# A change to a kernel

A Trainium2 kernel in Tile. Each change is traced through the code before it is run; then its result is given, and at the end why.

## The inputs

From the reference program:

~~~python
D_MODEL = 1024
BATCH = 1
SEQ = 256
DEPTH = 2
CHUNK = 64
EPS = 1e-6
GM_WIDTH = 1024
GM_GROUPS = 4
GM_BLOCK = 128
MLA_HEADS = 8
MLA_NOPE = 128
MLA_ROPE = 64
MLA_VDIM = 128
MLA_QK_DIM = MLA_NOPE + MLA_ROPE
MLA_Q_RANK = 384
MLA_KV_RANK = 256
MLA_WIDTH = MLA_HEADS * MLA_VDIM
ROPE_THETA = 10000.0
Q_BLOCK = 128
LRU_WIDTH = 1280
LRU_BLOCKS = 16
LRU_BW = LRU_WIDTH // LRU_BLOCKS
LRU_C = 8.0
CONV_W = 4
IN_SIZES = (GM_WIDTH, GM_WIDTH, GM_WIDTH, MLA_Q_RANK, MLA_KV_RANK, MLA_ROPE, MLA_WIDTH,
            LRU_WIDTH, LRU_WIDTH, D_MODEL, D_MODEL, D_MODEL)
N_IN = sum(IN_SIZES)
kernel_name = "hybrid_gmlp_mla_rglru_chunk_causal"
_drawn_inputs = setup_inputs
def setup_inputs(seed: int = 0) -> dict:
    key = jax.random.key(seed)
    ks = iter(jax.random.split(key, 32))
    L, D = DEPTH, D_MODEL
    def nrm(shape, scale):
        return jax.random.normal(next(ks), shape, jnp.float32) * scale
    def gain(shape):
        return 1.0 + nrm(shape, 0.02)
    a_init = jax.random.uniform(next(ks), (L, LRU_WIDTH), jnp.float32, 0.9, 0.999)
    s = a_init ** (1.0 / LRU_C)
    lam = jnp.log(s) - jnp.log1p(-s)
    return {
        "x": nrm((BATCH, SEQ, D), 1.0),
        "pre_norm_g": gain((L, D)),
        "w_in": nrm((L, D, N_IN), D ** -0.5),
        "gm_ln_g": gain((L, GM_WIDTH)),
        "gm_ln_b": nrm((L, GM_WIDTH), 0.02),
        "gm_ws": nrm((L, GM_GROUPS, GM_BLOCK, GM_BLOCK), GM_BLOCK ** -0.5),
        "gm_bs": 1.0 + nrm((L, GM_GROUPS, GM_BLOCK), 0.02),
        "mla_q_norm_g": gain((L, MLA_Q_RANK)),
        "mla_w_uq": nrm((L, MLA_Q_RANK, MLA_HEADS * MLA_QK_DIM), MLA_Q_RANK ** -0.5),
        "mla_kv_norm_g": gain((L, MLA_KV_RANK)),
        "mla_w_ukv": nrm((L, MLA_KV_RANK, MLA_HEADS * (MLA_NOPE + MLA_VDIM)), MLA_KV_RANK ** -0.5),
        "lru_conv_w": nrm((L, CONV_W, LRU_WIDTH), CONV_W ** -0.5),
        "lru_conv_b": nrm((L, LRU_WIDTH), 0.01),
        "lru_w_a": nrm((L, LRU_BLOCKS, LRU_BW, LRU_BW), LRU_BW ** -0.5),
        "lru_b_a": nrm((L, LRU_WIDTH), 0.01),
        "lru_w_x": nrm((L, LRU_BLOCKS, LRU_BW, LRU_BW), LRU_BW ** -0.5),
        "lru_b_x": nrm((L, LRU_WIDTH), 0.01),
        "lru_lambda": lam,
        "w_proj_a": nrm((L, GM_WIDTH, D), GM_WIDTH ** -0.5),
        "w_proj_b": nrm((L, MLA_WIDTH, D), MLA_WIDTH ** -0.5),
        "w_proj_c": nrm((L, LRU_WIDTH, D), LRU_WIDTH ** -0.5),
        "w_out": nrm((L, D, D), D ** -0.5),
        "post_norm_g": gain((L, D)),
    }
def setup_inputs(seed=0):
    import zlib
    import numpy as np
    out = dict(_drawn_inputs(seed))
    spreads = {}
    factors = {'gm_ln_g': 4.635,
     'gm_ln_b': 4.27,
     'gm_bs': 4.147,
     'mla_q_norm_g': 8.0,
     'mla_kv_norm_g': 8.0,
     'lru_b_a': 64.0,
     'lru_b_x': 64.0,
     'post_norm_g': 2.696,
     'lru_conv_b': 3.193}
    for name, (base, spread) in spreads.items():
        noise = np.random.default_rng([zlib.crc32(name.encode()), seed]).standard_normal(out[name].shape)
        drawn = base * np.exp(spread * noise) if base else spread * noise
        out[name] = __import__('jax').numpy.asarray(drawn.astype(out[name].dtype))
    for name, factor in factors.items():
        out[name] = (out[name] * factor).astype(out[name].dtype)
    return out
~~~

## The kernel

This version passes the check below. Parts that the changes do not touch are left out, as marked.

~~~python
from contextlib import ExitStack
import concourse.bass as bass
from concourse import mybir
from concourse._compat import with_exitstack
from concourse.masks import make_identity
F32 = mybir.dt.float32
F32R = mybir.dt.float32r
AF = mybir.ActivationFunctionType
ALU = mybir.AluOpType
AX = mybir.AxisListType
P = 128
L = 2
D = 1024
S = 256
NT = 2
EPS = 1e-6
KT = D // P
CW = 256
C_U, C_V, C_ZA, C_CQ, C_ZB, C_XC, C_ZC, C_GA, C_GB, C_GC = (
    0, 1024, 2048, 3072, 3776, 4800, 6080, 7360, 8384, 9408,
)
COLS = {"u": C_U, "v": C_V, "za": C_ZA, "zb": C_ZB, "xc": C_XC, "zc": C_ZC, "ga": C_GA, "gb": C_GB, "gc": C_GC}
QR, KVR = 384, 256
H, HN, HR, HV = 8, 128, 64, 128
W = 1280
NB, BW = 16, 80
GT = 5
CWID = 4
R_Q, R_KV, R_LG, R_LB, R_CW, R_CB, R_LAM, R_BA, R_BX, R_N = 0, 3, 5, 13, 21, 61, 71, 81, 97, 113
GB8, K1 = 8, 48
K2 = BW - K1
W2 = GB8 * BW
SLOT_W = 1296
ORDER = (
    ("wl", 0), ("xc", 0), ("turn", 0), ("xc", 1), ("conv", 0), ("uq", 0), ("conv", 1), ("xc", 2), ("ukv", 0),
    ("conv", 2), ("ukv", 1), ("decay", 0), ("ws", 0), ("xc", 3), ("uq", 1), ("attend", 0), ("shift", 0),
    ("uq", 2), ("v", 0),
    ("attend", 1), ("xc", 4), ("conv", 3), ("v", 1), ("conv", 4), ("uq", 3), ("attend", 2), ("split", 0),
    ("v", 2), ("v", 3), ("attend", 3), ("split", 1), ("norm", 0), ("u", 0), ("attend", 4),
    ("za", 0), ("u", 1), ("za", 1), ("attend", 5), ("u", 2), ("stack", 0), ("za", 2), ("u", 3), ("za", 3),
    ("la", 0), ("lx", 0), ("ga", 0), ("pa", 0), ("in", 0), ("stack", 1), ("ga", 1), ("r1", 0), ("pa", 1), ("la", 1), ("r2", 0),
    ("r3", 0), ("ga", 2), ("pa", 2), ("zb", 0), ("lx", 1), ("ga", 3), ("zb", 1), ("gb", 0), ("zb", 2), ("in", 1),
    ("zb", 3), ("r1", 1), ("pa", 3), ("pb", 0), ("r2", 1), ("gb", 1), ("pb", 1), ("r3", 1), ("zc", 0),
    ("gb", 2), ("pb", 2), ("zc", 1), ("zc", 2), ("zc", 3), ("zc", 4), ("gc", 0), ("pc", 0), ("gc", 1),
    ("gc", 2), ("pc", 1), ("gc", 3), ("pc", 2), ("rows", 0), ("pc", 3), ("gb", 3), ("pb", 3),
)
LATE = {"ga": 1, "gb": 1, "lx": 1, "pa": 1, "ukv": 1, "uq": 3, "v": 1, "xc": 1}
class Chunk:
    def __init__(self, kt, cols, src=None, lru=None, kind=None):
        self.kt, self.cols, self.src, self.lru, self.kind = kt, cols, src, lru, kind
    def part(self, which, k, c0, c1):
        if self.kind == "halves":
            return which[k // 4][:, k % 4, c0:c1]
        return which[:, k, c0:c1]
    def h(self, k, c0, c1):
        return self.part(self.hi, k, c0, c1)
    def l(self, k, c0, c1):
        return self.part(self.lo, k, c0, c1)
@with_exitstack
def tile_trunk(ctx: ExitStack, tc, I, out):
    nc = tc.nc
    const = ctx.enter_context(tc.tile_pool(name="const", bufs=1))
    wp = ctx.enter_context(tc.tile_pool(name="wp", bufs=1))
    sp = ctx.enter_context(tc.tile_pool(name="sp", bufs=16))
    tp = ctx.enter_context(tc.tile_pool(name="tp", bufs=1))
    sm = ctx.enter_context(tc.tile_pool(name="sm", bufs=2))
    dp = ctx.enter_context(tc.tile_pool(name="dp", bufs=1, space=bass.MemoryType.DRAM))
    psm = ctx.enter_context(tc.tile_pool(name="psm", bufs=1, space=bass.MemoryType.PSUM))
    n_ = [0]
    def nm(s):
        n_[0] += 1
        return f"{s}_{n_[0]}"
    def slot(s, shape, dt=F32):
        n = 1
        for v in shape:
            n *= v
        t = sp.tile([P, SLOT_W], dt, tag="slot", name=nm(s))
        v = t[:, :n]
        if len(shape) == 2:
            v = v.rearrange("p (a b) -> p a b", b=shape[1])
        return v
    def ring(pool, s, n, shape, dt=F32):
        bufs = [pool.tile(shape, dt, tag=f"{s}{i}", name=f"{s}{i}") for i in range(n)]
        turn = [0]
        def take(_=None):
            turn[0] += 1
            return bufs[(turn[0] - 1) % n]
        return take
    tmp = ring(tp, "t", 8, [P, 512])
    bank = ring(psm, "mm", 5, [P, 512])
    aux = ring(psm, "aux", 3, [P, 512])
    raw_ = ring(wp, "raw", 3, [P, 2048])
    pairs = [
        tuple(wp.tile([P, 2048], F32R, tag=f"{s}{i}", name=f"{s}{i}") for s in ("whi", "wlo")) for i in range(3)
    ]
    def small(s, n=1):
        return sm.tile([P, 16], F32, tag=s, name=nm(s))[:, :n]
    def f(x):
        return x.bitcast(F32)
    def v2(x, b):
        return x.rearrange("p (a b) -> p a b", b=b)
    mm = nc.tensor.matmul
    act = nc.scalar.activation
    V = nc.vector
    G = nc.gpsimd
    chunks = []
    def win(l, c0):
        return lambda: I["w_in"][l, :, c0 : c0 + CW].rearrange("(k p) c -> p k c", p=P)
    def proj(name, l, r0, nk, c0, n):
        return lambda: I[name][l, r0 : r0 + nk * P, c0 : c0 + n].rearrange("(k p) c -> p k c", p=P)
    ids = {}
    def add(key, c):
        ids[key] = len(chunks)
        chunks.append(c)
    for l in range(L):
        for j in range(4):
            c0, n = ((C_CQ, QR), (C_CQ + QR, KVR + HR))[j // 2]
            kind = "slot" if l and j == 3 else None
            add((l, "c", j), Chunk(4, n, proj("w_in", l, j % 2 * 4 * P, 4, c0, n), kind=kind))
        for key, j in ORDER:
            if key in COLS:
                c = Chunk(KT, CW, win(l, COLS[key] + j * CW))
            elif key == "uq":
                c = Chunk(3, 384, proj("mla_w_uq", l, 0, 3, j * 384, 384), kind="heads")
            elif key == "ukv":
                c = Chunk(2, 1024, proj("mla_w_ukv", l, 0, 2, j * 1024, 1024))
            elif key in ("la", "lx"):
                c = Chunk(GB8, 2 * BW, lru=("lru_w_" + key[1], l, j))
            elif key in ("pa", "pb", "pc"):
                c = Chunk(KT, CW, proj("w_proj_" + key[1], l, 0, KT, j * CW, CW))
            else:
                continue
            add((l, key, j), c)
            if key == "pc" and j % 2 == 0:
                add((l, "pd", j // 2), Chunk(2, 512, proj("w_proj_c", l, D, 2, j * CW, 512), kind="slot"))
        for j in (0, 2, 1, 3):
            add((l, "o", j), Chunk(KT, CW, proj("w_out", l, 0, KT, j * CW, CW), kind="halves" if j == 3 else None))
    state = {"dma": 0, "split": 0, "halves": False}
    def load(c, parts=1, mid=None):
        n = c.kt * c.cols
        c.raw = raw_()
        if c.lru is None:
            raw, src, m = v2(c.raw[:, :n], c.cols), c.src(), c.kt // parts
            for i in range(parts):
                nc.sync.dma_start(raw[:, i * m : (i + 1) * m], src[:, i * m : (i + 1) * m])
                if i == 0 and mid:
                    mid()
            return
        name, l, g = c.lru
        w = I[name][l, g * GB8 : (g + 1) * GB8].rearrange("b r c -> r b c")
        r1, r2 = (v2(c.raw[:, i * W2 : (i + 1) * W2], BW) for i in range(2))
        nc.sync.dma_start(r1[:BW], w)
        nc.sync.dma_start(r1[BW:], w[:K1])
        nc.sync.dma_start(r2[64 : BW + K2], w[64 - K2 :])
    def split(c, parts=1, mid=None):
        n = c.kt * c.cols
        if c.kind == "halves":
            c.hi, c.lo = [], []
            for i in range(2):
                src = v2(c.raw[:, i * 1024 : (i + 1) * 1024], CW)
                hi, lo = slot("whs", (4, CW), F32R), slot("wls", (4, CW), F32R)
                act(hi, src, AF.Copy)
                V.tensor_tensor(lo, src, f(hi), ALU.subtract)
                c.hi.append(hi)
                c.lo.append(lo)
            return
        if c.kind == "slot":
            hi, lo = slot("whs", (n,), F32R), slot("wls", (n,), F32R)
        else:
            c.pair = pairs.pop(0)
            hi, lo = c.pair
        c.hi, c.lo = v2(hi[:, :n], c.cols), v2(lo[:, :n], c.cols)
        if c.kind == "heads":
            raw = c.raw[:, :n].rearrange("p (k h r) -> p k h r", h=2, r=HN + HR)
            for a, b, o in ((0, HN, 0), (HN, HN + HR, 2 * HN)):
                w = b - a
                src = raw[:, :, :, a:b]
                h4, l4 = (v[:, :, o : o + 2 * w].rearrange("p k (h r) -> p k h r", r=w) for v in (c.hi, c.lo))
                act(h4, src, AF.Copy)
                V.tensor_tensor(l4, src, f(h4), ALU.subtract)
            return
        if c.lru:
            raw, r2 = c.raw[:, :W2], c.raw[64 : BW + K2, W2 : 2 * W2]
            act(hi[:, :W2], raw, AF.Copy)
            act(lo[64 : BW + K2, :W2], r2, AF.Copy)
            V.tensor_tensor(lo[:BW, :W2], raw[:BW], f(hi[:BW, :W2]), ALU.subtract)
            return
        for i in range(parts):
            w = slice(i * n // parts, (i + 1) * n // parts)
            act(hi[:, w], c.raw[:, w], AF.Copy)
            V.tensor_tensor(lo[:, w], c.raw[:, w], f(hi[:, w]), ALU.subtract)
            if i == 0 and mid:
                mid()
    def loads_to(i):
        while state["dma"] <= min(i, len(chunks) - 1):
            load(chunks[state["dma"]])
            state["dma"] += 1
    def pump(most=3, **how):
        while state["split"] < len(chunks) and most:
            c = chunks[state["split"]]
            if c.kind == "halves":
                if not state["halves"]:
                    return
            elif c.kind != "slot" and not pairs:
                return
            split(c, **how)
            how.pop("mid", None)
            state["split"] += 1
            most -= 1
            loads_to(state["split"] + 2)
    def get(*key):
        assert ids[key] < state["split"], key
        return chunks[ids[key]]
    def done(c, **how):
        pairs.append(c.pair)
        pump(**how)
    def fin(c, key, stage, **how):
        if LATE.get(key, 0) == stage:
            done(c, **how)
    def mm3(ps, lh, ll, rh, rl, start, stop):
        mm(ps, lh, rh, start=start, stop=False)
        mm(ps, lh, rl, start=False, stop=False)
        mm(ps, ll, rh, start=False, stop=stop)
    ident = const.tile([P, P], F32, name="ident")
    ones = const.tile([P, P], F32, name="ones")
    mhalf = const.tile([P, 2], F32, name="mhalf")
    cosT = const.tile([P, S], F32, name="cosT")
    sinT = const.tile([P, S], F32, name="sinT")
    cosK = const.tile([P, NT, 64], F32, name="cosK")
    sinK = const.tile([P, NT, 64], F32, name="sinK")
    krt = [const.tile([P, S], F32, name=f"krt{i}") for i in range(2)]
    hT = [const.tile([P, NT, KT, P], F32R, name=f"hT{i}") for i in range(2)]
    X = const.tile([P, NT, D], F32, name="X")
    def layer_consts(l, rows):
        G.memset(rows[64:R_N], 0.0)
        for name, r0, n in (
            ("mla_q_norm_g", R_Q, 3), ("mla_kv_norm_g", R_KV, 2), ("gm_ln_g", R_LG, 8), ("gm_ln_b", R_LB, 8),
            ("lru_conv_b", R_CB, 10), ("lru_lambda", R_LAM, 10),
        ):
            nc.sync.dma_start(rows[r0 : r0 + n], I[name][l].rearrange("(t p) -> t p", p=P))
        nc.sync.dma_start(rows[R_CW : R_CW + 40], I["lru_conv_w"][l].rearrange("w (t p) -> (w t) p", p=P))
        for name, r0 in (("lru_b_a", R_BA), ("lru_b_x", R_BX)):
            nc.sync.dma_start(rows[r0 : r0 + NB, :BW], I[name][l].rearrange("(b p) -> b p", p=BW))
        return {"rows": rows}
    def layer_gate_load(l, c):
        wsn = v2(tmp(), P)
        nc.sync.dma_start(wsn, I["gm_ws"][l].rearrange("g i j -> i g j"))
        bsb = const.tile([P, 512], F32, tag="bsb", name=nm("bsb"))
        nc.sync.dma_start(bsb, I["gm_bs"][l].rearrange("(o g) i -> o (g i)", o=1).to_broadcast([P, 512]))
        c["wsn"], c["bsb"] = wsn, bsb
    def layer_consts2(c):
        pt = const.tile([P, R_N], F32, tag="pt", name=nm("pt"))
        ps = aux("ptp")
        nc.tensor.transpose(ps[:, :R_N], c["rows"][:R_N], ident[:R_N, :R_N])
        V.tensor_copy(pt, ps[:, :R_N])
        c["pt"] = pt
    def layer_gate(c):
        ps = aux("wst")
        for g in range(4):
            nc.tensor.transpose(ps[:, g * P : (g + 1) * P], c["wsn"][:, g], ident)
        wst = const.tile([P, 512], F32, tag="wst", name=nm("wst"))
        act(wst, ps, AF.Copy)
        V.memset(v2(wst, P)[64:128, :, 0:64], 0.0)
        c["wst"] = wst
    def layer_decay(c):
        pt = c["pt"]
        lam = pt[:, R_LAM : R_LAM + 10]
        w = tmp("sp")
        neg, e, t, t2, p = (w[:, 16 * i : 16 * i + 10] for i in range(5))
# ... lines 270 to 282 left out
        sT = const.tile([P, 10], F32, tag="sT", name=nm("sT"))
        sA = const.tile([P, 10], F32, tag="sA", name=nm("sA"))
# ... lines 285 to 288 left out
    def row_bcast(name, l):
        t = slot(name, (D,))
        nc.sync.dma_start(t, I[name][l : l + 1].to_broadcast([P, D]))
        return t
    def sums(n):
        ss = small("ssq", n + 1)
        G.memset(ss[:, n : n + 1], EPS)
        return ss
    def rsqrt_sum(ss):
        r = small("rstd", 1)
        V.tensor_reduce(r, ss, axis=AX.X, op=ALU.add)
        G.tensor_tensor(r, r, mhalf[:, :1], ALU.pow)
        return r
    def mean_square(src, at):
        junk = tmp()
        act(junk[:, : src.shape[-1]], src, AF.Square, scale=D**-0.5, accum_out=at)
    def pre_norm(t, gains):
        ss = sums(2)
        for b in range(2):
            mean_square(X[:, t, b * 512 : (b + 1) * 512], ss[:, b : b + 1])
        r = rsqrt_sum(ss)
        h = slot("h", (D,))
        for b in range(2):
            cs = slice(b * 512, (b + 1) * 512)
            V.scalar_tensor_tensor(h[:, cs], X[:, t, cs], r, gains[b], ALU.mult, ALU.mult)
        return h
    def pre_transpose(t, h, take):
        for b in range(2):
            ps = take()
            for k in range(4):
                c0 = (b * 4 + k) * P
                nc.tensor.transpose(ps[:, k * P : (k + 1) * P], h[:, c0 : c0 + P], ident)
            hi = hT[0][:, t, b * 4 : b * 4 + 4]
            lo = hT[1][:, t, b * 4 : b * 4 + 4]
            act(hi, v2(ps, P), AF.Copy)
            V.tensor_tensor(lo, v2(ps, P), f(hi), ALU.subtract)
    def tok_mm(ps, c, t):
        for k in range(KT):
            lh, ll = hT[0][:, t, k], hT[1][:, t, k]
            rh, rl = c.h(k, 0, CW), c.l(k, 0, CW)
            mm(ps, lh, rh, start=k == 0, stop=False)
            mm(ps, lh, rl, start=False, stop=False)
            mm(ps, ll, rh, start=False, stop=k == KT - 1)
    def ch_mm(ps, c, seq=None):
        seq = seq or [(c, k, 0, hT[0][:, :, k], hT[1][:, :, k]) for k in range(KT)]
        for j in range(2):
            o = ps[:, j * S : (j + 1) * S]
            for i, (cc, k, c0, rh, rl) in enumerate(seq):
                a, b = c0 + j * P, c0 + (j + 1) * P
                oo = o if len(rh.shape) == 2 else v2(o, P)
                mm3(oo, cc.h(k, a, b), cc.l(k, a, b), rh, rl, i == 0, i == len(seq) - 1)
    def copy(e, o, i):
        if e == "A":
            act(o, i, AF.Copy)
        else:
            (V if e == "V" else G).tensor_copy(o, i)
    def split_act(hi, lo, src):
        act(hi, src, AF.Copy)
        V.tensor_tensor(lo, src, f(hi), ALU.subtract)
    with tc.manual_schedule():
# ... lines 349 to 365 left out
        def warm(n):
            for _ in range(n):
                mm(aux()[:, :P], ones, ones, start=True, stop=True)
        g0 = small("g0", KT)
        def first_norm(t):
            ss = sums(2)
            mean_square(X[:, t, :512], ss[:, 0:1])
            x = X[:, t, 512:]
            V.scalar_tensor_tensor(tmp(), x, 1.0 / D, x, ALU.mult, ALU.mult, accum_out=ss[:, 1:2])
            return rsqrt_sum(ss)
        def diagonal(r):
            d = tmp()[:, :P]
            V.tensor_scalar(d, ident, r, None, ALU.mult)
            return d
# ... lines 380 to 395 left out
        ps = aux()
# ... lines 397 to 399 left out
        def second_norm():
            r = first_norm(1)
            first_turn(0, d0, bank, lambda: ds.append(diagonal(r)))
            warm(1)
        split(chunks[0], parts=2, mid=second_norm)
        state["split"] = 1
        loads_to(3)
        def second_turn():
            first_turn(1, ds[0], aux, lambda: pump(1, parts=2))
            pump(parts=2)
        for l in range(L):
# ... lines 411 to 414 left out
            krr = [const.tile([P, 64], F32, tag=f"krr{t}", name=nm("krr")) for t in range(NT)]
# ... lines 416 to 433 left out
            def room():
                for c in free:
                    if c.kind != "slot":
                        done(c)
                free.clear()
# ... lines 439 to 516 left out
            def keys_values(j):
                c = get(l, "ukv", j)
                for i in range(2):
                    ps = bank()
                    for m in range(2):
                        a = (2 * i + m) * 256
                        for k in range(2):
                            mm3(ps[:, m * S : (m + 1) * S], c.h(k, a, a + P), c.l(k, a, a + P),
                                cT[0][:, 3 + k], cT[1][:, 3 + k], k == 0, k == 1)
                    act(kk[j][:, 2 * i : 2 * i + 2], v2(ps, S), AF.Copy)
                for t in range(NT):
                    ps = bank()
                    ts = slice(t * P, (t + 1) * P)
                    for k in range(2):
                        rh = c.hi[:, k].rearrange("p (h r) -> p h r", r=256)[:, :, P:]
                        rl = c.lo[:, k].rearrange("p (h r) -> p h r", r=256)[:, :, P:]
                        lh, ll = cT[0][:, 3 + k, ts], cT[1][:, 3 + k, ts]
                        mm(v2(ps, P), lh, rh, start=k == 0, stop=False)
                        mm(v2(ps, P), lh, rl, start=False, stop=False)
                        mm(v2(ps, P), ll, rh, start=False, stop=k == 1)
                    if t == 1:
                        fin(c, "ukv", 0)
                    act(vv[t][:, j * 512 : (j + 1) * 512], ps, AF.Copy)
                fin(c, "ukv", 1)
            def recur_in(j):
                c = get(l, "xc", j)
                ps = bank()
                ch_mm(ps, c)
                fin(c, "xc", 1)
                for i in range(2):
                    m = 2 * j + i
                    act(xp[m // GT][:, m % GT, 3:], ps[:, i * S : (i + 1) * S], AF.Copy)
                    act(xc[m // GT][:, m % GT], ps[:, i * S : (i + 1) * S], AF.Identity,
                        scale=pt[:, R_CW + 30 + m : R_CW + 31 + m], bias=pt[:, R_CB + m : R_CB + m + 1])
                fin(c, "xc", 0)
            def conv(j):
                for w in range(3):
                    for m in (2 * j, 2 * j + 1):
                        g, i = divmod(m, GT)
                        V.scalar_tensor_tensor(
                            xc[g][:, i], xp[g][:, i, w : w + S],
                            pt[:, R_CW + w * 10 + m : R_CW + w * 10 + m + 1], xc[g][:, i], ALU.mult, ALU.add,
                        )
            def conv_split(g):
                cv[g] = [xc[g]]
                for w in ("xh", "xl"):
                    x = slot(w, (GT, S), F32R)
                    if w == "xh":
                        act(x, xc[g], AF.Copy)
                    else:
                        V.tensor_tensor(x, xc[g], f(cv[g][1]), ALU.subtract)
                    d = dp.tile([GT * P, S], F32, tag=f"{w}{g}", name=nm(w))
                    nc.sync.dma_start(d.rearrange("(k p) s -> p k s", p=P), f(x))
                    cv[g] += [x, d]
            def conv_stack(g):
                _, _, dh, _, dl = cv[g]
                xs = [[slot("xs", (GB8 // 2, S), F32R) for _ in range(2)] for _ in range(2)]
                for i in range(2):
                    rows = slice(i * W2 // 2, (i + 1) * W2 // 2)
                    bh, bl = (d[rows].rearrange("(b r) s -> r b s", r=BW) for d in (dh, dl))
                    nc.sync.dma_start(f(xs[0][i][:BW]), bh)
                    nc.sync.dma_start(f(xs[0][i][BW:]), bl[:K1])
                    nc.sync.dma_start(f(xs[1][i][:BW]), bh)
                    nc.sync.dma_start(f(xs[1][i][BW : BW + K2]), bl[K1:])
                cv[g].append(xs)
            cv = {}
            oT = [slot("oT", (4, S)) for _ in range(2)]
            scale = 1.0 / float(HN + HR) ** 0.5
            hd = {}
            def scores(i):
                scs = [bank(), bank()]
                for a, sc in enumerate(scs):
                    h = 2 * i + a
                    qn, kn, kr = q[h // 4][:, h % 4], kk[h // 4][:, h % 4], krt[a]
                    qp = qr[:, i]
                    mm(sc[:, 0:P], qn[:, 0:P], kn[:, 0:P], start=True, stop=False)
                    mm(sc[:, 0:P], qp[:, 0:P], kr[:, 0:P], start=False, stop=True)
                    mm(sc[:, P : 3 * P], qn[:, P:], kn, start=True, stop=False)
                    mm(sc[:, P : 3 * P], qp[:, P:], kr, start=False, stop=True)
                return scs
            def softmax(scs):
                m = small("max", 6)
                for a, sc in enumerate(scs):
                    V.memset(v2(sc, P)[0:64, 0:3:2, 64:128], -1e30)
                    V.tensor_reduce(m[:, 3 * a : 3 * a + 3], v2(sc[:, : 3 * P], P), axis=AX.X, op=ALU.max)
                V.tensor_scalar(m, m, -scale, None, ALU.mult)
                m2 = v2(m, 3)
                V.tensor_tensor(m2[:, :, 1:2], m2[:, :, 1:2], m2[:, :, 2:3], ALU.min)
                p = [tmp()[:, : 3 * P], tmp()[:, : 3 * P]]
                s = small("sum", 4)
                for a, sc in enumerate(scs):
                    act(p[a][:, :P], sc[:, :P], AF.Exp, bias=m[:, 3 * a : 3 * a + 1], scale=scale,
                        accum_out=s[:, 2 * a : 2 * a + 1])
                    act(p[a][:, P:], sc[:, P : 3 * P], AF.Exp, bias=m[:, 3 * a + 1 : 3 * a + 2], scale=scale,
                        accum_out=s[:, 2 * a + 1 : 2 * a + 2])
                V.reciprocal(s, s)
# ... lines 613 to 616 left out
            def flip(p):
                ps = [aux(), aux()]
                for a in range(2):
                    for i in range(3):
                        nc.tensor.transpose(ps[a][:, i * P : (i + 1) * P], p[a][:, i * P : (i + 1) * P], ident)
                pT = [tmp()[:, : 3 * P], tmp()[:, : 3 * P]]
                for a in range(2):
                    act(pT[a], ps[a][:, : 3 * P], AF.Copy)
                return pT
            def values(i, pT):
                ps = aux()
                for a in range(2):
                    o = ps[:, a * S : (a + 1) * S]
                    hc = slice((2 * i + a) * P, (2 * i + a + 1) * P)
                    mm(o, vv[0][:, hc], pT[a][:, : 2 * P], start=True, stop=False)
                    mm(o[:, P:], vv[1][:, hc], pT[a][:, 2 * P :], start=False, stop=True)
                act(oT[i // 2][:, i % 2 * 2 : i % 2 * 2 + 2], v2(ps, S), AF.Copy)
            def attend(i):
                if i < 4:
                    scs = scores(i)
                if 0 <= i - 1 < 4:
                    hd["T", i - 1] = flip(hd[i - 1])
                if 0 <= i - 2 < 4:
                    values(i - 2, hd["T", i - 2])
                if i < 4:
                    hd[i] = softmax(scs)
            vn, bst = [], []
            st = [small(f"st{t}", 12) for t in range(NT)]
            def gate_values(j):
                c = get(l, "v", j)
                if not vn:
                    vn.extend(slot("vn", (D,)) for _ in range(NT))
                    bst.extend(sm.tile([P, 4, 6], F32, tag=f"bst{t}", name=nm("bst")) for t in range(NT))
# ... lines 650 to 659 left out
            def gate_norm(_):
                for t in range(NT):
                    V.bn_aggr(st[t][:, 0:2], bst[t])
                for t in range(NT):
                    G.tensor_scalar(st[t][:, 2:3], st[t][:, 1:2], 1.0, EPS, ALU.mult, ALU.add)
                    G.tensor_tensor(st[t][:, 3:4], st[t][:, 2:3], mhalf[:, :1], ALU.pow)
                    V.tensor_scalar(vn[t], vn[t], st[t][:, 0:1], st[t][:, 3:4], ALU.subtract, ALU.mult)
# ... lines 667 to 669 left out
            def gate_shift(_):
                ps = aux()
                mm(ps, ones, lc["wst"], start=True, stop=True)
                rb = tmp()
                act(rb, ps, AF.Copy)
                for k in range(KT):
                    gs = slice(k // 2 * P, (k // 2 + 1) * P)
                    G.tensor_scalar(shift[:, k], rb[:, gs], pt[:, R_LB + k : R_LB + k + 1], None, ALU.mult)
                    G.tensor_tensor(shift[:, k], shift[:, k], lc["bsb"][:, gs], ALU.add)
            def gate_u(j):
                c = get(l, "u", j)
                held["u"] = bank()
                ch_mm(held["u"], c)
                done(c)
            def gate_a(j):
# ... lines 685 to 699 left out
                for i in range(2):
                    ct = 2 * j + i
                    V.scalar_tensor_tensor(
                        v2(y[:, i * S : (i + 1) * S], P), v2(pm[:, i * S : (i + 1) * S], P),
                        pt[:, R_LG + ct : R_LG + ct + 1], shift[:, ct : ct + 1].to_broadcast([P, 2, P]),
                        ALU.mult, ALU.add,
                    )
                V.tensor_tensor(y, y, sg, ALU.mult)
                fin(c, "za", 0)
                g, i0 = j // 2, (j % 2) * 2
                split_act(ya[0][g][:, i0 : i0 + 2], ya[1][g][:, i0 : i0 + 2], v2(y, S))
                fin(c, "za", 2)
            acc = [slot("acc", (4, S)) for _ in range(2)]
            mg = [[slot("mg", (4, S), F32R) for _ in range(2)] for _ in range(2)]
            summed = [0] * 4
            def gate(key):
                def step(j):
                    c = get(l, key, j)
                    pg = bank()
                    ch_mm(pg, c)
                    fin(c, key, 1)
                    held[key, j] = tmp()
                    act(held[key, j], pg, AF.Sigmoid)
                    fin(c, key, 0)
                return step
            def gated(key, src, n):
                def step(j):
                    c = get(l, key, j)
                    pp, sg = bank(), held["g" + key[1], j]
                    seq = [(c, k, 0, *(src[w][k // n][:, k % n] for w in range(2))) for k in range(KT)]
                    if key == "pc":
                        d = get(l, "pd", j // 2)
                        for k in range(KT, 2 * n):
                            seq.append((d, k - KT, (j % 2) * CW, *(src[w][k // n][:, k % n] for w in range(2))))
                    ch_mm(pp, c, seq)
                    fin(c, key, 1)
                    g, i0 = j // 2, (j % 2) * 2
                    a = acc[g][:, i0 : i0 + 2]
                    if summed[j]:
                        V.tensor_tensor(sg, pp, sg, ALU.mult)
                        V.tensor_tensor(a, a, v2(sg, S), ALU.add)
                    else:
                        V.tensor_tensor(a, v2(sg, S), v2(pp, S), ALU.mult)
                    summed[j] += 1
                    if summed[j] == 3:
                        split_act(mg[0][g][:, i0 : i0 + 2], mg[1][g][:, i0 : i0 + 2], a)
                    fin(c, key, 0, parts=1 + (sum(summed) == 12))
                return step
            hs, gates = {}, {}
            def lru_gate(key, row):
                def step(g):
                    xs = cv[g][-1]
                    c = get(l, key, g)
                    wh, wl = (t.rearrange("p a b -> p (a b)") for t in (c.hi, c.lo))
                    d = dp.tile([GT * P, S], F32, tag=f"{key}{g}", name=nm(key))
                    rows = d.rearrange("(b r) s -> r b s", r=BW)
                    for b0 in range(0, GB8, 2):
                        ps, o = bank(), tmp()
                        for i in range(2):
                            b = b0 + i
                            ws = slice(b * BW, (b + 1) * BW)
                            x1, x2 = (x[b // 4][:, b % 4] for x in xs)
                            pb = ps[:BW, i * S : (i + 1) * S]
                            mm(pb, wh[:, ws], x1, start=True, stop=False)
                            mm(pb, wl[: BW + K2, ws], x2[: BW + K2], start=False, stop=True)
                        if b0 == GB8 - 2:
                            fin(c, key, 0)
                        for i in range(2):
                            r = row + g * GB8 + b0 + i
                            act(o[:BW, i * S : (i + 1) * S], ps[:BW, i * S : (i + 1) * S], AF.Sigmoid,
                                bias=pt[:BW, r : r + 1])
                        nc.sync.dma_start(rows[:, b0 : b0 + 2], v2(o[:BW], S))
                    fin(c, key, 1)
                    gates[key, g] = d
                return step
            def gate_in(g):
                for key in ("la", "lx"):
                    o = slot(key, (GT, S))
                    nc.sync.dma_start(o, gates[key, g].rearrange("(k p) s -> p k s", p=P))
                    gates[key, g] = o
            def recur1(g):
                r, ig = gates["la", g], gates["lx", g]
                a, u = slot("a", (GT, S)), slot("u", (GT, S))
                V.tensor_tensor(ig, ig, cv[g][0], ALU.mult)
                for m in range(GT):
                    act(a[:, m], r[:, m], AF.Exp, scale=lc["sA"][:, g * GT + m : g * GT + m + 1])
                for m in range(GT):
                    act(r[:, m], r[:, m], AF.Tanh, scale=lc["sT"][:, g * GT + m : g * GT + m + 1])
                V.tensor_tensor(u, a, a, ALU.mult)
                hs[g] = r, ig, a, u
            def recur2(g):
                r, ig, a, u = hs[g]
                V.scalar_tensor_tensor(u, u, 1.0, r, ALU.add, ALU.mult)
                V.tensor_scalar(u, u, 0.0, None, ALU.max)
                act(u, u, AF.Sqrt)
            def recur3(g):
                r, ig, a, u = hs[g]
                V.tensor_tensor(ig, ig, u, ALU.mult)
                for m in range(GT):
                    V.tensor_tensor_scan(r[:, m], a[:, m], ig[:, m], 0.0, ALU.mult, ALU.add)
                hs[g] = r
            yb = [[slot("yb", (4, S), F32R) for _ in range(2)] for _ in range(2)]
            yc = [[slot("yc", (GT, S), F32R) for _ in range(2)] for _ in range(2)]
            def gate_out(key, src, dst, n):
                def step(j):
                    c = get(l, key, j)
                    ps = bank()
                    ch_mm(ps, c)
                    fin(c, key, 1)
                    sg, y = tmp(), tmp()
                    act(sg, ps, AF.Sigmoid)
                    V.tensor_tensor(sg, ps, sg, ALU.mult)
                    runs = []
                    for m, k in [(2 * j, 2)] if 2 * j % n < n - 1 else [(2 * j, 1), (2 * j + 1, 1)]:
                        o = (m - 2 * j) * S
                        g, i0 = m // n, m % n
                        yy = v2(y[:, o : o + k * S], S)
                        V.tensor_tensor(yy, v2(sg[:, o : o + k * S], S), src[g][:, i0 : i0 + k], ALU.mult)
                        runs.append((dst[0][g][:, i0 : i0 + k], dst[1][g][:, i0 : i0 + k], yy))
                    fin(c, key, 0)
                    for r in runs:
                        split_act(*r)
                    fin(c, key, 2)
                return step
            gains = {}
            def rows(_):
                gains["post"] = row_bcast("post_norm_g", l)
                if l + 1 < L:
                    gains["pre"] = row_bcast("pre_norm_g", l + 1)
            steps = {
                "xc": recur_in, "turn": turn_ranks, "conv": conv, "uq": queries, "ukv": keys_values,
                "attend": attend, "v": gate_values, "norm": gate_norm, "split": conv_split, "stack": conv_stack,
                "shift": gate_shift, "u": gate_u, "za": gate_a,
                "in": gate_in, "la": lru_gate("la", R_BA), "lx": lru_gate("lx", R_BX), "r1": recur1, "r2": recur2, "r3": recur3,
                "ga": gate("ga"), "gb": gate("gb"), "gc": gate("gc"),
                "pa": gated("pa", ya, 4), "pb": gated("pb", yb, 4), "pc": gated("pc", yc, GT),
                "zb": gate_out("zb", oT, yb, 4), "zc": gate_out("zc", hs, yc, GT), "rows": rows,
                "decay": lambda _: layer_decay(lc), "ws": lambda _: layer_gate(lc), "wl": lambda _: layer_gate_load(l, lc),
            }
            for key, j in ORDER:
                steps[key](j)
            state["halves"] = True
            pump()
            state["halves"] = False
            def omm(po, t, j, ks):
                c = get(l, "o", j)
                ts = slice(t * P, (t + 1) * P)
                for k in ks:
                    mh, ml = mg[0][k // 4][:, k % 4, ts], mg[1][k // 4][:, k % 4, ts]
                    rh, rl = c.h(k, 0, CW), c.l(k, 0, CW)
                    mm(po[j], mh, rh, start=k == 0, stop=False)
                    mm(po[j], mh, rl, start=False, stop=False)
                    mm(po[j], ml, rh, start=False, stop=k == KT - 1)
            def outs():
                b = {0: bank(), 2: bank(), 1: aux(), 3: aux()}
                return {j: b[j][:, :CW] for j in b}
            def post_part(po, j, ss, y):
                mean_square(po[j], ss[:, j : j + 1])
                post_gain(po, j, y)
            def post_gain(po, j, y):
                cs = slice(j * CW, (j + 1) * CW)
                V.tensor_tensor(y[:, cs], po[j], gains["post"][:, cs], ALU.mult)
            def post_norm(t, r, y):
                for c0, c1 in ((0, 512), (512, 1024)) if l + 1 < L else ((0, 512), (512, 768), (768, 1024)):
                    V.scalar_tensor_tensor(X[:, t, c0:c1], y[:, c0:c1], r, X[:, t, c0:c1], ALU.mult, ALU.add)
                    if l == L - 1:
                        nc.sync.dma_start(out[0, t * P : (t + 1) * P, c0:c1], X[:, t, c0:c1])
            po, ss, y = outs(), sums(4), slot("y", (D,))
            for j, ks in ((0, range(6)), (2, range(6)), (0, range(6, 8)), (2, range(6, 8)), (1, range(8)), (3, range(8))):
# ... lines 869 to 872 left out
            po, ss, y = outs(), sums(4), slot("y", (D,))
            for i, j in enumerate((0, 2, 1, 3)):
                omm(po, 1, j, range(KT))
                if i == 0 and l + 1 < L:
# ... lines 877 to 891 left out
_INS = [
# ... lines 893 to 896 left out
def _rope_tables():
    import numpy as np
    pos = np.arange(S, dtype=np.float32)
    inv = np.float32(10000.0) ** (-np.arange(0, HR, 2, dtype=np.float32) / np.float32(HR))
    ang = pos[:, None] * inv[None, :].astype(np.float32)
    c, s = np.cos(ang).astype(np.float32), np.sin(ang).astype(np.float32)
    cos_k = np.concatenate([c, c], axis=1)
    sin_k = np.concatenate([-s, s], axis=1)
    cos_t = np.concatenate([cos_k.T, cos_k.T], axis=0)
    sin_t = np.concatenate([sin_k.T, sin_k.T], axis=0)
    return {k: np.ascontiguousarray(v) for k, v in
            (("cosT", cos_t), ("sinT", sin_t), ("cosK", cos_k), ("sinK", sin_k))}
def kernel(**inputs):
# ... lines 910 to 918 left out
    for name, value in given.items():
        a = _np.ascontiguousarray(value)
        arrays[f"in_{name}_dram"] = a
        args[name] = nc.dram_tensor(
            f"in_{name}_dram", a.shape, _mybir.dt.from_np(a.dtype), kind="ExternalInput"
        ).ap()
    out = nc.dram_tensor("out_0_dram", (1, S, D), F32, kind="ExternalOutput").ap()
# ... lines 926 to 930 left out
~~~

## The check

Each version is built for the chip and then run in the instruction-level simulator with its race detector on. The run must end, and the outputs must be finite and agree with the reference within bounds. A version can fail by a data race, a semaphore race, a deadlock, NaN or inf, wrong values, a read of memory that it has not written, or a refusal by the build. The simulator fills memory that was never written with NaN and refuses most reads of bytes that still belong to an earlier tile. Tile gives a tile its slot at its first write; tiles of one tag take their slots in the order in which the code first writes them, while other ready work may be reordered; a deadlock over slots is found when the kernel is built.

## Change 1, to the kernel above

~~~diff
--- before.py
+++ after.py
@@ -26,25 +26,27 @@
 NB, BW = 16, 80
 GT = 5
 CWID = 4
-R_Q, R_KV, R_LG, R_LB, R_CW, R_CB, R_LAM, R_BA, R_BX, R_N = 0, 3, 5, 13, 21, 61, 71, 81, 97, 113
-GB8, K1 = 8, 48
+R_Q, R_KV, R_LG, R_LB, R_CW, R_CB, R_LAM, R_N = 0, 3, 5, 13, 21, 61, 71, 81
+GB8, K1 = 8, 47
 K2 = BW - K1
 W2 = GB8 * BW
+B1 = BW + 1
 SLOT_W = 1296
 ORDER = (
     ("wl", 0), ("xc", 0), ("turn", 0), ("xc", 1), ("conv", 0), ("uq", 0), ("conv", 1), ("xc", 2), ("ukv", 0),
     ("conv", 2), ("ukv", 1), ("decay", 0), ("ws", 0), ("xc", 3), ("uq", 1), ("attend", 0), ("shift", 0),
     ("uq", 2), ("v", 0),
-    ("attend", 1), ("xc", 4), ("conv", 3), ("v", 1), ("conv", 4), ("uq", 3), ("attend", 2), ("split", 0),
-    ("v", 2), ("v", 3), ("attend", 3), ("split", 1), ("norm", 0), ("u", 0), ("attend", 4),
-    ("za", 0), ("u", 1), ("za", 1), ("attend", 5), ("u", 2), ("stack", 0), ("za", 2), ("u", 3), ("za", 3),
-    ("la", 0), ("lx", 0), ("ga", 0), ("pa", 0), ("in", 0), ("stack", 1), ("ga", 1), ("r1", 0), ("pa", 1), ("la", 1), ("r2", 0),
-    ("r3", 0), ("ga", 2), ("pa", 2), ("zb", 0), ("lx", 1), ("ga", 3), ("zb", 1), ("gb", 0), ("zb", 2), ("in", 1),
-    ("zb", 3), ("r1", 1), ("pa", 3), ("pb", 0), ("r2", 1), ("gb", 1), ("pb", 1), ("r3", 1), ("zc", 0),
+    ("attend", 1), ("xc", 4), ("v", 1), ("uq", 3), ("attend", 2),
+    ("v", 2), ("v", 3), ("attend", 3), ("norm", 0), ("u", 0), ("attend", 4), ("split", 0),
+    ("za", 0), ("u", 1), ("za", 1), ("conv", 3), ("attend", 5), ("stack", 0), ("u", 2), ("za", 2), ("conv", 4),
+    ("u", 3), ("split", 1), ("za", 3), ("la", 0), ("ga", 0), ("pa", 0), ("lx", 0), ("ga", 1), ("pa", 1),
+    ("in", 0), ("stack", 1), ("ga", 2), ("pa", 2), ("r1", 0), ("zb", 0), ("la", 1), ("r2", 0), ("ga", 3), ("pa", 3),
+    ("r3", 0), ("lx", 1), ("zb", 1), ("zb", 2), ("in", 1), ("zb", 3), ("gb", 0), ("r1", 1), ("pb", 0), ("gb", 1),
+    ("r2", 1), ("pb", 1), ("r3", 1), ("zc", 0),
     ("gb", 2), ("pb", 2), ("zc", 1), ("zc", 2), ("zc", 3), ("zc", 4), ("gc", 0), ("pc", 0), ("gc", 1),
     ("gc", 2), ("pc", 1), ("gc", 3), ("pc", 2), ("rows", 0), ("pc", 3), ("gb", 3), ("pb", 3),
 )
-LATE = {"ga": 1, "gb": 1, "lx": 1, "pa": 1, "ukv": 1, "uq": 3, "v": 1, "xc": 1}
+LATE = {"ga": 1, "gb": 1, "la": 1, "lx": 1, "pa": 1, "ukv": 1, "uq": 3, "v": 1, "xc": 1}
 class Chunk:
     def __init__(self, kt, cols, src=None, lru=None, kind=None):
         self.kt, self.cols, self.src, self.lru, self.kind = kt, cols, src, lru, kind
@@ -150,8 +152,9 @@
         w = I[name][l, g * GB8 : (g + 1) * GB8].rearrange("b r c -> r b c")
         r1, r2 = (v2(c.raw[:, i * W2 : (i + 1) * W2], BW) for i in range(2))
         nc.sync.dma_start(r1[:BW], w)
-        nc.sync.dma_start(r1[BW:], w[:K1])
-        nc.sync.dma_start(r2[64 : BW + K2], w[64 - K2 :])
+        nc.sync.dma_start(r1[B1:], w[:K1])
+        nc.sync.dma_start(c.raw[BW:B1, :W2], I[name.replace("_w_", "_b_")][l : l + 1, g * W2 : (g + 1) * W2])
+        nc.sync.dma_start(r2[64 : B1 + K2], w[K1 - (B1 - 64) :])
     def split(c, parts=1, mid=None):
         n = c.kt * c.cols
         if c.kind == "halves":
@@ -180,10 +183,10 @@
                 V.tensor_tensor(l4, src, f(h4), ALU.subtract)
             return
         if c.lru:
-            raw, r2 = c.raw[:, :W2], c.raw[64 : BW + K2, W2 : 2 * W2]
+            raw, r2 = c.raw[:, :W2], c.raw[64 : B1 + K2, W2 : 2 * W2]
             act(hi[:, :W2], raw, AF.Copy)
-            act(lo[64 : BW + K2, :W2], r2, AF.Copy)
-            V.tensor_tensor(lo[:BW, :W2], raw[:BW], f(hi[:BW, :W2]), ALU.subtract)
+            act(lo[64 : B1 + K2, :W2], r2, AF.Copy)
+            V.tensor_tensor(lo[:B1, :W2], raw[:B1], f(hi[:B1, :W2]), ALU.subtract)
             return
         for i in range(parts):
             w = slice(i * n // parts, (i + 1) * n // parts)
@@ -232,15 +235,12 @@
     hT = [const.tile([P, NT, KT, P], F32R, name=f"hT{i}") for i in range(2)]
     X = const.tile([P, NT, D], F32, name="X")
     def layer_consts(l, rows):
-        G.memset(rows[64:R_N], 0.0)
         for name, r0, n in (
             ("mla_q_norm_g", R_Q, 3), ("mla_kv_norm_g", R_KV, 2), ("gm_ln_g", R_LG, 8), ("gm_ln_b", R_LB, 8),
             ("lru_conv_b", R_CB, 10), ("lru_lambda", R_LAM, 10),
         ):
             nc.sync.dma_start(rows[r0 : r0 + n], I[name][l].rearrange("(t p) -> t p", p=P))
         nc.sync.dma_start(rows[R_CW : R_CW + 40], I["lru_conv_w"][l].rearrange("w (t p) -> (w t) p", p=P))
-        for name, r0 in (("lru_b_a", R_BA), ("lru_b_x", R_BX)):
-            nc.sync.dma_start(rows[r0 : r0 + NB, :BW], I[name][l].rearrange("(b p) -> b p", p=BW))
         return {"rows": rows}
     def layer_gate_load(l, c):
         wsn = v2(tmp(), P)
@@ -574,10 +574,10 @@
                 for i in range(2):
                     rows = slice(i * W2 // 2, (i + 1) * W2 // 2)
                     bh, bl = (d[rows].rearrange("(b r) s -> r b s", r=BW) for d in (dh, dl))
-                    nc.sync.dma_start(f(xs[0][i][:BW]), bh)
-                    nc.sync.dma_start(f(xs[0][i][BW:]), bl[:K1])
-                    nc.sync.dma_start(f(xs[1][i][:BW]), bh)
-                    nc.sync.dma_start(f(xs[1][i][BW : BW + K2]), bl[K1:])
+                    for x, b in ((xs[0][i], bl[:K1]), (xs[1][i], bl[K1:])):
+                        G.memset(f(x[64:96]), 1.0)
+                        nc.sync.dma_start(f(x[:BW]), bh)
+                        nc.sync.dma_start(f(x[B1 : B1 + b.shape[0]]), b)
                 cv[g].append(xs)
             cv = {}
             oT = [slot("oT", (4, S)) for _ in range(2)]
@@ -746,7 +746,7 @@
                     fin(c, key, 0, parts=1 + (sum(summed) == 12))
                 return step
             hs, gates = {}, {}
-            def lru_gate(key, row):
+            def lru_gate(key):
                 def step(g):
                     xs = cv[g][-1]
                     c = get(l, key, g)
@@ -761,13 +761,10 @@
                             x1, x2 = (x[b // 4][:, b % 4] for x in xs)
                             pb = ps[:BW, i * S : (i + 1) * S]
                             mm(pb, wh[:, ws], x1, start=True, stop=False)
-                            mm(pb, wl[: BW + K2, ws], x2[: BW + K2], start=False, stop=True)
+                            mm(pb, wl[: B1 + K2, ws], x2[: B1 + K2], start=False, stop=True)
                         if b0 == GB8 - 2:
                             fin(c, key, 0)
-                        for i in range(2):
-                            r = row + g * GB8 + b0 + i
-                            act(o[:BW, i * S : (i + 1) * S], ps[:BW, i * S : (i + 1) * S], AF.Sigmoid,
-                                bias=pt[:BW, r : r + 1])
+                        act(o[:BW], ps[:BW], AF.Sigmoid)
                         nc.sync.dma_start(rows[:, b0 : b0 + 2], v2(o[:BW], S))
                     fin(c, key, 1)
                     gates[key, g] = d
@@ -830,7 +827,7 @@
                 "xc": recur_in, "turn": turn_ranks, "conv": conv, "uq": queries, "ukv": keys_values,
                 "attend": attend, "v": gate_values, "norm": gate_norm, "split": conv_split, "stack": conv_stack,
                 "shift": gate_shift, "u": gate_u, "za": gate_a,
-                "in": gate_in, "la": lru_gate("la", R_BA), "lx": lru_gate("lx", R_BX), "r1": recur1, "r2": recur2, "r3": recur3,
+                "in": gate_in, "la": lru_gate("la"), "lx": lru_gate("lx"), "r1": recur1, "r2": recur2, "r3": recur3,
                 "ga": gate("ga"), "gb": gate("gb"), "gc": gate("gc"),
                 "pa": gated("pa", ya, 4), "pb": gated("pb", yb, 4), "pc": gated("pc", yc, GT),
                 "zb": gate_out("zb", oT, yb, 4), "zc": gate_out("zc", hs, yc, GT), "rows": rows,
~~~

### Trace

1. The diff, hunk by hunk.
   - Constants: the gate biases leave `rows` and `pt` (`R_N` 113→81). `K1` 48→47, so `K2`=33; new `B1`=81.
   - `ORDER`: conv 3, conv 4, both splits, both stacks, the la/lx/in/r1–r3 steps, zb and pa 3 move. `LATE` gains `la`.
   - `load`: a bias row goes to `c.raw[80:81, :640]`; weights go to rows 81–127, and `r2` takes rows 64–113.
   - `split`: the lru branch uses `B1`.
   - `layer_consts`: one memset and two DMAs removed.
   - `conv_stack`: memset of 1.0 on partitions 64–95 of four `slot` tiles, then DMAs around row 80.
   - `lru_gate`: K of the second matmul is 114, and one Sigmoid has no bias.

2. Do the constants still tile `rows`? The starts are 0, 3, 5, 13, 21, 61, 71, with lengths 3, 2, 8, 8, 40, 10, 10, which end at 81. Every one of the 81 rows is written at all 128 columns, so the removed `G.memset(rows[64:R_N], 0.0)` covered only the 80-wide bias rows. `ident[:R_N, :R_N]` follows the new number. No remaining read uses `R_BA` or `R_BX`. This closes.

3. Do the weight rows line up? `r1[:BW]` is w[0:80], row 80 is bias, and `r1[B1:]` has 47 rows for `w[:47]`. `r2[64:114]` has 50 rows and `w[47-17:]` is w[30:80], also 50, so row 81 holds w[47]. `"lru_w_a".replace` gives `lru_b_a`, and slice `g*640:(g+1)*640` is ordered block, then column, like `ws = b*80`. `act(hi[:, :W2], raw)` reads 128 written rows. `lo[64:114]` is written from `r2`, then `lo[:81]` is overwritten with the residuals; Tile orders that overlap.

4. Do the activation rows line up? `x[64:96]` is 1.0; the DMA to `x[:80]` overwrites 64–79, and the DMA at 81 covers 81–127 (47 rows) or 81–113 (33). Row 80 stays 1.0. The first matmul reads all 128 rows and the second `x2[:114]`, so the unwritten 114–127 of the second tile are not read. The sum is wh·xh + wh·xl + wl·xh + b_hi + b_lo. GpSimd writes SBUF here, not PSUM, from partition 64. The values close.

5. Does `act(o[:BW], ps[:BW], AF.Sigmoid)` read unwritten PSUM? Both i=0 (columns 0–255) and i=1 (256–511) are written. The group of i=0 has ended before the `start=True` of i=1; the Trainium skill's PSUM page says that clearing touches bits and not data.

6. Do chunks still arrive in order? `chunks` is built from the same `ORDER`, so the assert in `get` sees them in use order. `la` now releases its pair at stage 1, after the loop; `fin` runs `done` once.

7. Does a ring tile get overwritten early? `held["ga", j]` is consumed by the directly following `pa j`. Between gb 0 and pb 0 only r1 1 stands, and between gb 1 and pb 1 only r2 1; these take no `tmp`. The attention tiles span the same za and v steps as before. Closed on the printed lines.

8. Data order: conv 2 precedes split 0, conv 4 precedes split 1, stack 1 precedes la 1, and lx 1 precedes in 1. Fine.

9. Can the 16 buffers of tag `slot` hold the new order? Lines 667–669, which follow `gate_norm`, and 439–516 are left out, so where `shift`, `ya`, `xc` and `xp` are made is unseen. Space bounds it: raw 24576, pairs 49152, slots 82944 and tmp 16384 give 173056; the printed const tiles give about 35.9 KB. That is near 208.9 KB of about 212,800 before the `sm` tiles. A 4096-byte `shift` does not fit outside the slots, nor do the larger sets, so they are counted as slots.

10. Test of that count on the passing order, at r1 0: xc1, oT 2, ya 4, acc 1, la and lx 2, xs 4, a and u 2 is 16 (xc0 is last read by the multiply before `a`). At zb 0: xc1, oT 2, ya 4, acc 2, one `r`, xs 4, yb 2 is again 16. The count fits the pool exactly.

11. New order at za 2: xp1, xc 2, shift, vn 2, oT 2, xs 4, ya 4 is 16. It fits.

12. New order at split 1: conv 4 has released xp1, leaving xc 2, shift, vn 2, oT 2, ya 4, xs 4 = 15. `xh` takes the sixteenth. `xl` is a seventeenth, while `xh` is still needed by that subtract. Which release is nearest? shift is read by za 3, after split 1. vn is needed by za 3 too, as far as the partly hidden `gate_a` shows. xs waits for la 0 and lx 0, and ya for pa 3. In code order none precedes `xl`, and za 3's VectorE work stands behind it on the same engine.

13. Later, at r1 0: pa 2 has now opened acc[1] with stack 1's xs live. xc1, oT 2, ya 4, acc 2, la and lx 2, xs 4 is 15; `a` is 16 and `u` is 17. Releases come from pa 3 (ya), lx 1 (xs) and r3 0, all after it. zb 0 asks for two more yb tiles before any of them. r3 0 itself needs `u`.

14. Could reordering save it? za 3 needs no new slot, so a scheduler allowed to run it ahead of the blocked `xl` would release vn and shift; pa 3 could likewise run ahead of `u`. The body stands under `tc.manual_schedule()`, whose freedom is not visible. If each engine keeps written order, both points are cycles.

15. Weighing: bias folding, shapes and initialisation close. The slot demand exceeds 16 at split 1 and again at r1 0, where the earlier order came to exactly 16. The likeliest failure is a slot deadlock found at build, first at `xl` of split 1. The remaining doubt is the scheduler's freedom and the unseen allocations; if those allow it, the version would pass.

Verdict before the run: it deadlocks (chance of passing: 36 in 100).

### Result

The version deadlocked.

~~~text
DeadlockException: Deadlock detected!
Tile u_89_2319 (needed by I-2331, InstTensorTensor from kernel.py::785) is waiting for a slot of tag 'slot' of pool 'sp' (bufs=16); all of that tag's slots are held by a_88_2318, acc_38_404, acc_39_405, la_82_2190, lx_83_2192, oT_29_395, oT_30_396, xc_28_392, xs_84_2194, xs_85_2195, xs_86_2196, xs_87_2197, ya_33_399, ya_34_400, ya_35_401, ya_36_402.
If the tiles on a line above must be live at the same time, raise bufs= for their tag or give some of them another tag.
  line 923, in kernel: with _tile.TileContext(nc) as tc:
~~~

## Trying a fix

Step 13 found this fault: `u_89_2319` is the seventeenth `slot` tile at `("r1", 0)`, and among the sixteen holders `acc_39_405` is the one opened early, by `("pa", 2)`. The group-0 recurrence must finish before `acc[1]` and the first `yb` pair open.

~~~diff
--- before.py
+++ after.py
@@ -41,6 +41,6 @@
     ("za", 0), ("u", 1), ("za", 1), ("conv", 3), ("attend", 5), ("stack", 0), ("u", 2), ("za", 2), ("conv", 4),
     ("u", 3), ("split", 1), ("za", 3), ("la", 0), ("ga", 0), ("pa", 0), ("lx", 0), ("ga", 1), ("pa", 1),
-    ("in", 0), ("stack", 1), ("ga", 2), ("pa", 2), ("r1", 0), ("zb", 0), ("la", 1), ("r2", 0), ("ga", 3), ("pa", 3),
-    ("r3", 0), ("lx", 1), ("zb", 1), ("zb", 2), ("in", 1), ("zb", 3), ("gb", 0), ("r1", 1), ("pb", 0), ("gb", 1),
+    ("in", 0), ("stack", 1), ("r1", 0), ("ga", 2), ("r2", 0), ("r3", 0), ("pa", 2), ("zb", 0), ("la", 1), ("ga", 3), ("pa", 3),
+    ("lx", 1), ("zb", 1), ("zb", 2), ("in", 1), ("zb", 3), ("gb", 0), ("r1", 1), ("pb", 0), ("gb", 1),
     ("r2", 1), ("pb", 1), ("r3", 1), ("zc", 0),
     ("gb", 2), ("pb", 2), ("zc", 1), ("zc", 2), ("zc", 3), ("zc", 4), ("gc", 0), ("pc", 0), ("gc", 1),
~~~

At `u` the live tiles become xc1, oT 2, ya 4, acc 1, la, lx, xs 4, `a` and `u`: 16. `r3 0` leaves 13; `pa 2` makes 14 and `zb 0` makes 16, then `pa 3` and `lx 1` free eight. Chunk order is unchanged, and the moved steps take no `tmp`. The count has no slack, and a later shortage in layer 1 or a fault in the bias rows may still be hidden, but a pass is likely. Chance of passing: 86 in 100.

The patched version passed the check.

The run confirms that finishing `("r3", 0)` before `("pa", 2)` fits the 16 buffers in both layers and that the bias rows pass; it was not run on a chip. The patch cures the fault for the check and keeps the bias folding. It gives up the placing of the group-0 recurrence among `pa 2`, `zb 0`, `la 1` and `pa 3`. By count, `("stack", 1)` and `("la", 1)` behind `("r3", 0)` would also fit, untested, so the try's "must finish before `acc[1]`" is stricter than the slots require.

## Why change 1 failed

The deciding rule comes from the message: a tile's first write waits while all slots of its tag are held by live tiles, and here every release that could help stands behind the blocked write. The first kernel was protected by its order: all of group 0's recurrence came before `("pa", 2)`, so only one `acc` was open when `a` and `u` were first written.

On a chip. The build stops while the instructions are being ordered, so no program exists and nothing reaches a chip.

The trace in hindsight. The forecast was right, and step 13 decided it. Step 15's "first at `xl` of split 1" is false: `xs_84` to `xs_87` and `a_88` come later in code order and held slots. Step 12's release argument rested on the left-out part of `gate_a`. It took za 3 as blocked by VectorE, but the printed line reads `pm`, so `vn` is likely last read on TensorE and can be freed while VectorE waits; the message does not show this. Step 14's "both points are cycles" fails for split 1: the patched version leaves `("split", 1)` before `("za", 3)` and passed. The first run settles its doubt for `u`. Step 2's "covered only the 80-wide bias rows" is false: the memset wrote rows 64 to 112, and the DMAs wrote rows 64 to 80 again, so its removal is still harmless.

To carry over. When steps that open or release pool tiles are reordered, recount the live tiles of the tag at each first write. For each awaited release, check which engine makes the last read and whether its operands, split weights included, are produced behind the blocked instruction.
